# A change to a kernel

A Trainium2 kernel in raw Bass. Each change is traced through the code before it is run; then its result is given, and at the end why.

## The inputs

From the reference program:

~~~python
D_MODEL = 1024
BATCH = 1
SEQ = 128
DEPTH = 2
DEC_BATCH = 1
DEC_SEQ = 256
PAST_LEN = 128
GRID_W = 64
N_EVEN = (DEPTH + 1) // 2
N_ODD = DEPTH // 2
EPS = 1e-6
GN_EPS = 64e-5
ROPE_BASE = 10000.0
Q_BLOCK = 128
H_A = 4
DK_A = 64
DV_A = 128
ALPHA_RANK = 16
GATE_NORM = 16.0
CHUNK = 64
H_B = 8
N_B = 64
W_LORA = 64
A_LORA = 64
G_LORA = 128
H_C = 8
Q_RANK = 256
KV_RANK = 128
NOPE_C = 64
ROPE_C = 32
DV_C = 64
H_D = 4
DH_D = 64
DV_D = 128
N_EXPERTS = 16
N_GROUPS = 4
EXPERTS_PER_GROUP = N_EXPERTS // N_GROUPS
TOP_K = 2
D_FF_EXPERT = 512
MIX_WIDTH = H_A * DV_A + H_B * N_B
EVEN_SPLITS = (H_A * DK_A, H_A * DK_A, H_A * DV_A, H_A * DV_A, 2 * ALPHA_RANK,
               H_B * N_B, H_B * N_B, H_B * N_B, 2 * W_LORA, 2 * A_LORA, G_LORA)
ODD_SPLITS = (Q_RANK, KV_RANK, ROPE_C, H_D * 2 * DH_D, H_D * 2 * DH_D, H_D * DV_D)
EVEN_COLS = sum(EVEN_SPLITS)
ODD_COLS = sum(ODD_SPLITS)
kernel_name = 'hybrid_diffusion_prefix_trunk_step'
~~~

The reference program's inputs, by name, type and shape:

~~~text
x_prompt: float32 [1, 128, 1024]
x_sample: float32 [1, 256, 1024]
state_gla: float32 [1, 1, 2, 4, 64, 128]
state_rwkv: float32 [1, 1, 2, 8, 64, 64]
cache_mla_ckv: float32 [1, 1, 128, 128]
cache_mla_krope: float32 [1, 1, 128, 32]
cache_diff_k: float32 [1, 1, 4, 2, 128, 64]
cache_diff_v: float32 [1, 1, 4, 128, 128]
c: float32 [1, 1024]
c_ctx: float32 [1024]
norm_g: float32 [2, 2, 1024]
w_mod: float32 [2, 1024, 6144]
b_mod: float32 [2, 6144]
ev_w_in: float32 [1, 1024, 3488]
gla_a_up: float32 [1, 2, 16, 256]
gla_a_b: float32 [1, 2, 256]
gla_o_g: float32 [1, 128]
rw_w0: float32 [1, 2, 512]
rw_w2: float32 [1, 2, 64, 512]
rw_a0: float32 [1, 2, 512]
rw_a2: float32 [1, 2, 64, 512]
rw_g2: float32 [1, 128, 512]
rw_kk: float32 [1, 512]
rw_ka: float32 [1, 512]
rw_rk: float32 [1, 8, 64]
rw_gn_g: float32 [1, 512]
rw_gn_b: float32 [1, 512]
ev_w_out: float32 [1, 1024, 1024]
od_w_in: float32 [1, 1024, 1952]
mla_qa_g: float32 [1, 256]
mla_q_up: float32 [1, 256, 768]
mla_kva_g: float32 [1, 128]
mla_kv_up: float32 [1, 128, 1024]
mla_qn_g: float32 [1, 96]
mla_kn_g: float32 [1, 96]
diff_qn_g: float32 [1, 64]
diff_kn_g: float32 [1, 64]
diff_lam: float32 [1, 4, 64]
diff_subln_g: float32 [1, 128]
od_w_out: float32 [1, 1024, 1024]
moe_w_router: float32 [1024, 16]
moe_b_router: float32 [16]
moe_w_gate: float32 [2, 16, 1024, 512]
moe_w_up: float32 [2, 16, 1024, 512]
moe_w_down: float32 [2, 16, 512, 1024]
~~~

## The kernel

This version passes the check below. Parts that the changes do not touch are left out, as marked.

~~~python
import math
from contextlib import ExitStack
import concourse.bass as bass
from concourse import mybir
F32 = mybir.dt.float32
I32 = mybir.dt.int32
ALU = mybir.AluOpType
ACT = mybir.ActivationFunctionType
AX = mybir.AxisListType
P = 128
D = 1024
KD = D // P
TILES = 3
NTOK = TILES * P
CH = 64
EPS = 1e-6
GN_EPS = 64e-5
NE = 16
FF = 512
# ... lines 20 to 22 left out
EWL, EAA, EGL, EAL, EKB, ER, EQ, EK_, EVB, EV, EG, EVEN = 0, 128, 256, 384, 416, 928, 1440, 1696, 1952, 2464, 2976, 3488
OCQ, OCKV, OKR, OQD, OKD, OVD, ODD = 0, 256, 384, 416, 928, 1440, 1952
RW = math.exp(-0.5)
# ... lines 26 to 37 left out
GRP = 32
# ... lines 39 to 44 left out
FS = 384
# ... lines 46 to 74 left out
def build(nc, io, known):
    seen = {}
    count = {"pe": 0, "act": 0, "dve": 0, "pool": 0}
    with ExitStack() as ctx:
        def sb(name, cols, rows=P):
            return ctx.enter_context(nc.sbuf_tensor(name, [rows, cols], F32))
        sems = {}
        def sem(name):
            if name not in sems:
                sems[name] = ctx.enter_context(nc.semaphore(name))
            return sems[name]
        for e in count:
            sem(e)
        def tick(engine, *name):
            count[engine] += 1
            if name:
                seen[name] = (engine, count[engine])
            return sem(engine), 1
        def when(*name):
            engine, value = known.get(name, ("pe", 1)) if known is not None else ("pe", 1)
            if known and name not in known:
                raise KeyError(name)
            return sem(engine), value
# ... lines 98 to 105 left out
        PB = ctx.enter_context(nc.psum_tensor("PB", [P, 8, 512], F32))
# ... lines 107 to 115 left out
        small = sb("small", 256)
# ... lines 117 to 125 left out
        def C(name, lo=0, n=None):
            s, w = _C[name]
            return cst[:, s + lo:s + (w if n is None else lo + n)]
# ... lines 129 to 138 left out
        ident = C("ident")
# ... lines 140 to 148 left out
        E = take(2 * EVEN).rearrange("p (t n) -> p t n", t=2)
        rowsE = take(NROW_E)
        oG = take(2 * 512).rearrange("p (t n) -> p t n", t=2)
        yR = take(2 * 512).rearrange("p (t n) -> p t n", t=2)
        kkn = take(2 * 512).rearrange("p (t n) -> p t n", t=2)
        loT = take(2 * 512).rearrange("p (t j n) -> p t j n", t=2, j=4)
# ... lines 155 to 160 left out
        TQ = take(4 * 512)
        TT = TQ.rearrange("p (j a n) -> p j a n", j=4, a=4)
        RH, UU, WW = [TQ[:, 512 * n:512 * n + 512].rearrange("p (h n) -> p h n", h=8) for n in range(3)]
# ... lines 164 to 169 left out
        aup = take(512)
        w2 = take(512)
        a2 = take(512)
        tmpE = take(512), take(512)
        gla_gain = take(128)
        rw_gains = gate[:, 3 * D:4 * D]
        g2w = gate[:, 2 * D:2 * D + 512]
# ... lines 177 to 183 stand in the diff
        GT = spare[:, 1792:2304].rearrange("p (a h n) -> p a h n", a=2, h=4)
        att = spare[:, 2304:2560].rearrange("p (h n) -> p h n", h=4)
# ... lines 186 to 241 left out
        def R(rows, name, lo=0, n=None):
            s, w = _R[name]
            return rows[:, s + lo:s + (w if n is None else lo + n)]
        EARLY_MODS = 4
        mods_unit = {(0, 0): (0, 4), (0, 1): (0, 5), (1, 0): (0, 6), (1, 1): (0, 7), (1, 2): (0, 8), (1, 3): (0, 9)}
# ... lines 247 to 257 left out
        first, three = len(stream), EARLY_MODS + 7
# ... lines 259 to 286 left out
        half = NE // 2
# ... lines 288 to 303 left out
        units = [[(0, 0), (0, 1)], [(0, 0), (1, 1), (1, 0), (0, 1)]]
        block = ctx.enter_context(nc.Block())
        @block.sync
        def _(sp):
# ... lines 308 to 322 left out
            def experts(l):
# ... lines 324 to 340 left out
                sp.wait_ge(*when("rows", l))
# ... lines 342 to 346 left out
                with sp.If(n_extra > 0):
# ... lines 348 to 350 left out
                    with sp.Fori(0, NX) as i:
# ... lines 352 to 354 left out
                        sp.dma_start(xb[0:CAP, 0, :], Xd[bass.ds(i * CAP + XROW, CAP), :]).then_inc(X["rows"][0][0], 16)
# ... lines 356 to 364 left out
            for t in range(TILES):
                sp.dma_start(xv[:, t, :], io["x"][t]).then_inc(sem("ld_x"), 16)
            load(*stream[1])
            sp.dma_start(cst[:, :], io["consts"]).then_inc(sem("ld_const"), 16)
# ... lines 369 to 375 left out
            for t in range(TILES):
                sp.wait_ge(*when("x_moe", 1, t))
                sp.dma_start(io["y"][t], xv[:, t, :]).then_inc(sem("st_y"), 16)
            sp.wait_ge(sem("st_y"), TILES * 16)
        @block.gpsimd
        def _(pool):
            def dma(dst, src, name):
                pool.dma_start(dst, src).then_inc(sem(name), 16)
            dma(cols[:, :], io["cols"], "ld_cols")
            nc.gpsimd.memset(aup, 0.0).then_inc(*tick("pool", "aup0"))
            nc.gpsimd.memset(SG, 0.0).then_inc(*tick("pool", "SG0"))
            nc.gpsimd.memset(SR, 0.0).then_inc(*tick("pool", "SR0"))
# ... lines 388 to 394 stand in the diff
            dma(a2, io["rw_a2"], "ld_even")
            dma(g2w, io["rw_g2"], "ld_gain")
            dma(rw_gains, io["rows_gain"][0:1024].partition_broadcast(P), "ld_gain")
            dma(gla_gain, io["rows_gain"][1024:1152].partition_broadcast(P), "ld_gain")
# ... lines 399 to 402 left out
            def level_blocks(g, n, q, v, lvl):
# ... lines 404 to 413 left out
                if v == 1:
# ... lines 415 to 417 left out
                    nc.gpsimd.tensor_tensor(XT, bc(C("eye"), 1, 4), XT, ALU.subtract).then_inc(*tick("pool", "XT", *w, 0))
# ... lines 419 to 423 left out
            def gla_kept(g, n, d, step):
# ... lines 425 to 427 left out
                else:
                    pool.wait_ge(*when("g_dec", g, n))
# ... lines 430 to 433 left out
            def prep(g, n, a, name, i):
                pool.wait_ge(*when(name, g, n))
                k = tok[n % 2]
                rows = kkn[:, i, :] if a == 0 else E[:, i, ER:ER + 512]
                mul(k[:, a, :], k[:, a, :], rows, "tok" + name, g, n)
# ... lines 439 to 520 left out
        def _(pe):
            reader = [None] * 8
            def claim(b, *name):
                if reader[b] is not None:
                    pe.wait_ge(*when(*reader[b]))
                reader[b] = name
            def mm(out, lhsT, rhs, start=True, stop=True, **k):
                return nc.tensor.matmul(out, lhsT, rhs, start=start, stop=stop, **k)
# ... lines 529 to 533 left out
            def mod_rows(l, n, h, bank):
                w = slot[where[("modr", l, n)]]
                if h == 0:
                    chunk_landed("modr", l, n)
                    claim(bank, "mrow", l, n)
                for j in range(4):
                    ins = mm(PB[32 * j:32 * j + 32, bank, :], scTv[:, 4 * h + j, :], w[:, 4 * h + j, :], h == 0, h == 1)
                if h == 1:
                    ins.then_inc(*tick("pe", "modr", l, n))
            def mod_columns(l, n, bank, b, at=0):
                pe.wait_ge(*when("mrow", l, n))
                if at == 0:
                    claim(bank, "modT", l, n)
                reader[bank] = ("modT", l, n)
                for j in range(4):
                    ins = mm(PB[:, bank, at + 2 * j:at + 2 * j + 2], mrow[:, b, 128 * j:128 * j + 128], C("fold"))
                ins.then_inc(*tick("pe", "modp", l, n))
            def spread_gates(l, s, ns=range(4)):
                for n in ns:
# ... lines 553 to 555 left out
                    mm(PB[:, bank, :], C("ones"), diag[s][:, n, :]).then_inc(*tick("pe", "spread", l, s, n))
# ... lines 557 to 656 left out
            def gla_rates(g, i):
                pe.wait_ge(*when("loT", g, i))
# ... lines 659 to 662 left out
            def gla_sums(g, n):
                i, d = units[g][n]
                inc, rest = (C("le"), C("gt")) if d == 0 else (C("ge"), C("lt"))
                la = LA[:, i, 256 * d:256 * d + 256]
                pe.wait_ge(*when("la", g, i))
                claim(7, "g_exp", g, n)
                mm(PB[:, 7, 0:256], inc, la)
                mm(PB[:, 7, 256:512], rest, la).then_inc(*tick("pe", "gcum", g, n))
# ... lines 671 to 682 stand in the diff
                claim(7, "GT", g, n)
                for a in range(2):
                    for h in range(4):
                        ins = both(lambda c, r: mm(PB[r, 7, 256 * a + 64 * h:256 * a + 64 * h + 64], tg[r, a, 64 * h:64 * h + 64],
# ... lines 687 to 694 left out
            def gla_add(g, n, step):
                i, d = units[g][n]
                r = slice(64, 128) if (step, 1 - step)[d] else slice(0, 64)
                if step == 0:
                    pe.wait_ge(*when("gend", g, n))
                claim(7, "gS", g, n, step)
                for h in range(4):
                    for e in range(2):
                        ins = mm(PB[64 * e:64 * e + 64, 7, 128 * h:128 * h + 128], tg[r, 2, 64 * h:64 * h + 64],
                                 E[r, i, EV + 128 * h:EV + 128 * h + 128])
                ins.then_inc(*tick("pe", "gu", g, n, step))
            def gla_read(g, n, step):
                i, d = units[g][n]
                r = slice(64, 128) if (step, 1 - step)[d] else slice(0, 64)
                if step == 0:
                    pe.wait_ge(*when("gatt", g, n))
                    claim(6, "gout", g, n)
                    for h in range(4):
                        both(lambda c, r: mm(PB[r, 6, 128 * h:128 * h + 128], att[r, h, :], E[r, i, EV + 128 * h:EV + 128 * h + 128],
                                             h == 0, False, skip_group_check=True))
                else:
                    pe.wait_ge(*when("gS", g, n, 0))
                for h in range(4):
                    ins = mm(PB[r, 6, 128 * h:128 * h + 128], GT[r, 0, h, :], SG[r, d, h, :], False, h == 3, skip_group_check=True)
                ins.then_inc(*tick("pe", "gr", g, n, step))
            def both(op):
                for c in range(2):
                    ins = op(c, slice(64 * c, 64 * c + 64))
                return ins
# ... lines 724 to 738 stand in the diff
                claim(banks[0], "e_exc", *u)
                mm(PB[:, banks[0], :], exc, lw).then_inc(*tick("pe", "sum_exc", *u))
                claim(banks[1], "e_dec", *u)
                mm(PB[:, banks[1], :], inc, lw).then_inc(*tick("pe", "sum_inc", *u))
            def turns(g, n):
# ... lines 744 to 747 left out
                for j in range(4):
                    claim(TURN[j], "TT", g, n, j)
                    for a in range(4):
                        ins = tp(PB[:, TURN[j], 128 * a:128 * a + 128], k[:, a, 128 * j:128 * j + 128])
                    ins.then_inc(*tick("pe", "tT", g, n, j))
            def gram(g, n):
# ... lines 754 to 760 stand in the diff
                        T = TT[:, 2 * q + jj, :, :]
                        for a in range(2):
                            for b in range(2):
                                k = slice(64 * b, 64 * b + 64)
                                ins = both(lambda c, r: mm(PB[r, first + b, 256 * jj + 128 * a:256 * jj + 128 * a + 128],
# ... lines 766 to 777 stand in the diff
                    ins = both(lambda c, r: mm(PB[r, bank, at + 64 * m:at + 64 * m + 64], left[r, 4 * q + m, :],
                                               right[r, 4 * q + m, :]))
# ... lines 780 to 782 left out
            def masked(h, a, ar):
                at = 256 * (h // 2 % 2) + 128 * a + 64 * ar
                return G4[:, 2 * (h // 4) + h % 2, at:at + 64]
            def levels(g, n, last):
                i, d = units[g][n]
                def between(q):
                    if q == 0:
                        for p in range(2):
                            pe.wait_ge(*when("G", g, n, p))
                        claim(6, "RH", g, n)
                        for h in range(8):
# ... lines 794 to 808 stand in the diff
                        gla_att(g, n)
                        gla_add(g, n, 0)
                        if not last:
# ... lines 812 to 823 stand in the diff
                        pe.wait_ge(*when("XT", g, n, q, v - 1))
# ... lines 825 to 830 left out
            def solve(g, n):
                i, d = units[g][n]
                k = tok[n % 2]
                for q in range(2):
# ... lines 835 to 841 left out
                    pe.wait_ge(*when("RH", g, n))
                    claim(4 + q, "U", g, n, q)
                    product(4 + q, 0, q, XT8, RH).then_inc(*tick("pe", "uu", g, n, q))
                claim(2, "S", g, n, 1)
                claim(3, "Y", g, n)
                for h in range(8):
                    both(lambda c, r: mm(PB[64 - 64 * c:128 - 64 * c, 2, 64 * h:64 * h + 64], k[r, 3, 64 * h:64 * h + 64],
# ... lines 849 to 858 stand in the diff
                    for h in range(4 * q, 4 * q + 4):
                        both(lambda c, r: mm(PB[r, 1, 64 * h:64 * h + 64], WW[r, place(h), :], k[r, 2, 64 * h:64 * h + 64]))
# ... lines 861 to 867 stand in the diff
                        both(lambda c, r: mm(PB[64 - 64 * c:128 - 64 * c, 2, 64 * h:64 * h + 64], k[r, 2, 64 * h:64 * h + 64],
# ... lines 869 to 875 stand in the diff
                r = slice(64 * c, 64 * c + 64)
# ... lines 877 to 887 left out
                out.then_inc(*tick("pe", "yy", g, n, step))
# ... lines 889 to 893 left out
            def even_gate(g, i, bank, *reads):
                pe.wait_ge(sem("ld_gain"), 48)
                claim(bank, *reads)
                mm(PB[:, bank, :], loT[:, i, 2, :], g2w).then_inc(*tick("pe", "gm", g, i))
# ... lines 898 to 935 left out
            def rows_T(L, i, c, b):
                pe.wait_ge(*loads_of(L, L["rows"][0][b], L["rows"][1], i, c))
# ... lines 938 to 943 left out
            def strips(bank, stat, cap, w, lo, hi, start, stop):
                rows = [stat[:, GRP * s:GRP * s + GRP] for s in range(cap // GRP)]
# ... lines 946 to 954 left out
            def gate_up(L, i, c, b, cap):
# ... lines 956 to 959 left out
                first = FS if cap == CAP else FF // 2
# ... lines 961 to 993 left out
            def experts(l):
                L = base_loop[l]
                def banks_free(*banks):
                    for b in banks:
                        if reader[b] is not None:
                            pe.wait_ge(*when(*reader[b]))
# ... lines 1000 to 1079 left out
            def attend():
                units = [(t, m) for t in range(TILES) for m in range(16)]
# ... lines 1082 to 1179 left out
            for g, tiles in enumerate(((0,), (1, 2))):
                for t in tiles:
                    for b in range(2):
                        pe.wait_ge(*when("hT", 0, 0, t, b))
                def ahead(n):
# ... lines 1185 to 1191 stand in the diff
                    if n == 1:
                        for i in range(len(tiles)):
# ... lines 1194 to 1222 left out
                for n in range(len(units[g])):
                    last = n + 1 == len(units[g])
# ... lines 1225 to 1254 left out
        def _(act):
# ... lines 1256 to 1258 left out
            def fn(out, in_, f, *name, **k):
                step(nc.scalar.activation(out, in_, f, **k), *name)
# ... lines 1261 to 1291 left out
            def modulated(l, s, tiles=range(TILES)):
                for t in tiles:
                    act.wait_ge(*when("xnT", l, s, t, 1))
                    cond = 0 if t == 0 else 1
                    for k in range(4, 8):
                        fn(hTv[:, k, t * P:(t + 1) * P], PB[:, 7, 128 * (k - 4):128 * (k - 4) + 128], ACT.Identity,
                           *(("hT", l, s, t, 1) if k == 7 else ()), scale=mulAv[:, l, s, k, cond:cond + 1],
                           bias=modTv[:, l, 24 * s + k, cond:cond + 1])
# ... lines 1300 to 1383 left out
            def mod_row(l, n, bank, b):
                act.wait_ge(*when("modr", l, n))
                fn(mrow[:, b, :], PB[:, bank, :], ACT.Copy, "mrow", l, n)
# ... lines 1387 to 1393 left out
            def gla_sums(g, n):
                s = 1.0 / 16
                act.wait_ge(*when("gcum", g, n))
                if n:
                    act.wait_ge(*when("gu", g, n - 1, 1))
                fn(tg[:, 0, :], PB[:, 7, 0:256], ACT.Exp, scale=s, bias=C("bias", 7, 1))
                fn(tg[:, 1, :], PB[:, 7, 0:256], ACT.Exp, scale=-s)
                fn(tg[:, 2, :], PB[:, 7, 256:512], ACT.Exp, "g_exp", g, n, scale=s)
            def totals(g, n):
# ... lines 1403 to 1412 stand in the diff
                    act.wait_ge(*when("gr", g, n - 1, 1))
                fn(GT.rearrange("p a h n -> p (a h n)"), PB[:, 7, :], ACT.Copy, "GT", g, n)
            def prep(g, n, part, banks):
                u, k, d = (g, n), tok[n % 2], units[g][n][1]
                if part == 0:
                    act.wait_ge(*when("zw", *u))
                    if n:
                        act.wait_ge(*when("totals", g, n - 1))
                    fn(tmpE[0], PB[:, banks[0], :], ACT.Tanh, "lw", *u, scale=0.5)
                    act.wait_ge(*when("za", *u))
                    if n:
                        act.wait_ge(*when("tokm", g, n - 1))
                    fn(tmpE[1], PB[:, banks[1], :], ACT.Tanh, "aa", *u, scale=0.5)
                elif part == 1:
                    act.wait_ge(*when("sum_exc", *u))
                    if n > 1:
                        act.wait_ge(*when("uu", g, n - 2, 1))
                    fn(k[:, 0, :], PB[:, banks[0], :], ACT.Exp, "e_exc", *u, scale=-RW / 2, bias=C("bias", 3 * d, 1))
                    act.wait_ge(*when("sum_inc", *u))
                    fn(k[:, 1, :], PB[:, banks[1], :], ACT.Exp, "e_inc", *u, scale=-RW / 2, bias=C("bias", 3 * d + 2, 1))
                else:
                    act.wait_ge(*when("rates", *u))
                    fn(tmpE[1], PB[:, banks[1], :], ACT.Exp, "e_dec", *u, scale=RW / 2, bias=C("bias", 3 * d + 1, 1))
            def turns(g, n):
                for j in (0, 2):
                    act.wait_ge(*when("tT", g, n, j))
                    fn(TT[:, j, :, :].rearrange("p a n -> p (a n)"), PB[:, TURN[j], :], ACT.Copy, "TT", g, n, j)
# ... lines 1440 to 1445 stand in the diff
                        fn(set_of(T18, q), PB[:, q, 0:256], ACT.Copy, "T1", g, n, q, v)
# ... lines 1447 to 1458 stand in the diff
                            silu_gate(1, 0)
# ... lines 1460 to 1462 left out
                    if v == 4 and not last:
# ... lines 1464 to 1473 stand in the diff
            def gla_root(g, i):
# ... lines 1475 to 1478 left out
            def rows_copy(L, i, c, b):
                act.wait_ge(*steps_of(L, "xT_p", i, c))
                act.wait_ge(*steps_of(L, "gu", i, c - L["k"]))
                nc.scalar.activation(xT[:, b, 0:4 * CAP], PB[:, 0, 0:4 * CAP], ACT.Copy).then_inc(L["S"]["xT_a"], 1)
# ... lines 1483 to 1487 left out
            def store(L, i, c, b, row, cap):
# ... lines 1489 to 1491 left out
                nc.scalar.activation(yb[:, b, 0:n], PB[:, 6, 0:n], ACT.Copy).then_inc(L["S"]["y_a"], 1)
                act.wait_ge(*steps_of(L, "y_a", i, c))
                act.wait_ge(*steps_of(L, "y_v", i, c))
                act.dma_start(Yd[row, 0:2 * n], yb[0:cap, b, 0:2 * n]).then_inc(L["stores"][0][b], 16)
# ... lines 1496 to 1503 left out
            def experts(l):
                L = base_loop[l]
                rows_copy(L, None, 0, 0)
                nc.scalar.activation(xT[:, 0, 4 * CAP:8 * CAP], PB[:, 1, 0:4 * CAP], ACT.Copy).then_inc(L["S"]["xT_v"], 1)
# ... lines 1508 to 1553 left out
            for g, tiles in enumerate(((0,), (1, 2))):
# ... lines 1555 to 1586 left out
                    gla_rates(g, i)
                if g == 0:
# ... lines 1589 to 1598 stand in the diff
                end("act", f"units{g}")
            act.wait_ge(*when("gm", 1, 0))
# ... lines 1601 to 1605 left out
            for l in range(2):
                if l == 1:
# ... lines 1608 to 1619 left out
                    for u in range(16, 48):
# ... lines 1621 to 1632 left out
                        scale = (96 if m < 8 else 64) ** -0.5
                        fn(prob[:, u % 2, 0:n], PB[:, SCORES[u % 4], 0:n], ACT.Exp, "prob", u,
                           bias=small[:, 64 + u % 4:65 + u % 4], scale=scale, accum_out=small[:, 240 + u % 4:241 + u % 4])
# ... lines 1636 to 1668 left out
        def _(dve):
# ... lines 1670 to 1673 left out
            def tt(out, a, b, op, *name):
                step(V.tensor_tensor(out, a, b, op), *name)
# ... lines 1676 to 1680 left out
            def cp(out, a, *name):
                step(V.tensor_copy(out, a), *name)
# ... lines 1683 to 1689 left out
            def mod_chunk(l, n, bank, at=0):
                dve.wait_ge(*when("modp", l, n))
                tt(modTv[:, l, 4 * n:4 * n + 4, :], PB[:, bank, at:at + 8].rearrange("p (j c) -> p j c", c=2),
                   bc(cols[:, COL_BM + 48 * l + 4 * n:COL_BM + 48 * l + 4 * n + 4], 2, 2), ALU.add, "modT", l, n)
                for s in range(2):
                    if n == 6 * s + 3:
                        ng = bc(cols[:, COL_NG + 8 * (2 * l + s):COL_NG + 8 * (2 * l + s) + 8], 2, 2)
                        stt(mulAv[:, l, s, :, :], modTv[:, l, 24 * s + 8:24 * s + 16, :], 1.0, ng, ALU.add, ALU.mult,
                            "mulA", l, s)
# ... lines 1699 to 1769 left out
            def gla_state(g, n, step):
                d = units[g][n][1]
                dve.wait_ge(*when("kept", g, n, step))
                dve.wait_ge(*when("gu", g, n, step))
                if step:
                    dve.wait_ge(*when("gr", g, n, 1))
# ... lines 1776 to 1788 stand in the diff
                if part == 0:
                    dve.wait_ge(*when("aa", *u))
                    if n > 1:
                        dve.wait_ge(*when("ms", g, n - 2, 0))
                    stt(k[:, 2, :], tmpE[1], 1.0, kkn[:, i, :], ALU.add, ALU.mult)
                elif part == 1:
                    stt(k[:, 3, :], tmpE[1], -1.0, R(rowsE, "rw_ka"), ALU.add, ALU.mult, "rates", *u)
                elif part == 2:
                    stt(k[:, 3, :], k[:, 3, :], 2.0, E[:, i, EKB:EKB + 512], ALU.add, ALU.mult)
                elif part == 3:
                    dve.wait_ge(*when("e_dec", *u))
                    tt(k[:, 2, :], k[:, 2, :], tmpE[1], ALU.mult)
                    tt(k[:, 3, :], k[:, 3, :], tmpE[1], ALU.mult, "tokm", *u)
                else:
                    dve.wait_ge(*when("e_exc", *u))
                    tt(k[:, 0, :], k[:, 0, :], kkn[:, i, :], ALU.mult, "toke_exc", *u)
                    dve.wait_ge(*when("e_inc", *u))
                    tt(k[:, 1, :], k[:, 1, :], E[:, i, ER:ER + 512], ALU.mult, "toke_inc", *u)
            def turns(g, n):
                for j in (1, 3):
                    dve.wait_ge(*when("tT", g, n, j))
                    cp(TT[:, j, :, :].rearrange("p a n -> p (a n)"), PB[:, TURN[j], :], "TT", g, n, j)
            def gram(g, n):
# ... lines 1812 to 1818 stand in the diff
                           PB[:, first + b, :].rearrange("p (x n) -> p x n", x=4), bc(tri, 1, 4), ALU.mult,
                           *(("G", g, n, q) if b else ()))
# ... lines 1821 to 1827 stand in the diff
                for v in range(1, 6):
                    if v == 4:
                        gla_att(g, n)
                    for q in range(2):
# ... lines 1832 to 1835 left out
                               ALU.subtract, "X", g, n, q, v)
                        dve.wait_ge(*when("dxt", g, n, q, v))
# ... lines 1838 to 1844 stand in the diff
                        if v == 1:
# ... lines 1846 to 1851 left out
                            rwkv_scaled(1, 1, tmpE[1])
# ... lines 1853 to 1862 stand in the diff
                i, d = units[g][n]
                c = (step, 1 - step)[d]
                r = slice(64 - 64 * c, 128 - 64 * c)
                new = SM if step == 0 else SR
# ... lines 1867 to 1878 stand in the diff
                red(v, h8(tmp, 4))
                ts(v, v, 1.0 / 128, EPS, ALU.mult, ALU.add, "var", "og", g, i)
# ... lines 1881 to 1946 left out
            def route(l):
# ... lines 1948 to 1952 left out
                rank, f0, f1, gw, row, ge = w(48), w(48), w(48), w(48), w(48), w(48)
# ... lines 1954 to 1985 left out
                place = v16(PB[:, 3, 0:48])
# ... lines 1987 to 2039 left out
                V.tensor_copy(xT[:, b, 4 * CAP:8 * CAP], PB[:, 1, 0:4 * CAP]).then_inc(L["S"]["xT_v"], 1)
# ... lines 2041 to 2044 left out
                V.tensor_tensor(hid[:, b, 0:n], sil[:, b, 0:n], PB[:, 4 + b, 0:n], ALU.mult).then_inc(L["S"]["hid"], 1)
# ... lines 2046 to 2048 left out
                V.tensor_copy(hidT[:, b, 0:KF * cap], PB[:, 0, 0:KF * cap]).then_inc(L["S"]["hT_v"], 1)
# ... lines 2050 to 2053 left out
                V.tensor_copy(yb[:, b, n:2 * n], PB[:, 7, 0:n]).then_inc(L["S"]["y_v"], 1)
# ... lines 2055 to 2307 left out
            for g, tiles in enumerate(((0,), (1, 2))):
                if g == 0:
                    step(V.memset(loT[32:64, :, 3, :], 1.0))
# ... lines 2311 to 2317 stand in the diff
                    if g and n == 0:
# ... lines 2319 to 2347 left out
                first = [i not in [k for k, d in units[g][:n]] for n, (i, d) in enumerate(units[g])]
                for n in range(len(units[g])):
                    turns(g, n)
                    if n:
# ... lines 2352 to 2361 stand in the diff
                    dve.wait_ge(*when("state_out_p"))
                    cp(stg, PB[:, 0, :].rearrange("p (h n) -> p h n", h=8), "state_out")
                    cp(small[:, 72:73], small[:, 70:71], "state_out_T")
# ... lines 2365 to 2395 left out
def constants():
# ... lines 2397 to 2409 left out
    row, col = np.arange(P)[:, None] % CH, np.arange(CH)[None, :]
# ... lines 2411 to 2431 left out
    for kind, dim in (("c", 32), ("d", 64)):
        half = dim // 2
# ... lines 2434 to 2443 left out
def layout(i):
# ... lines 2445 to 2453 left out
    a["x"] = np.concatenate([i["x_prompt"].reshape(1, P, D), i["x_sample"].reshape(2, P, D)], 0)
    cc = np.stack([column(i["c_ctx"]), column(i["c"][0])], 2).reshape(P, 16)
    a["cols"] = np.concatenate([cc, column(i["norm_g"].reshape(-1)), column(i["b_mod"].reshape(-1))], 1)
# ... lines 2457 to 2462 stand in the diff
        for m, n in enumerate(("moe_w_gate", "moe_w_up")):
            a[f"w_moe{l}{m}"] = i[n][l].reshape(NE, KD, P, FF).transpose(0, 2, 1, 3).reshape(NE, P, CHUNK)
# ... lines 2465 to 2471 stand in the diff
    a["b_router"] = i["moe_b_router"]
# ... lines 2473 to 2479 stand in the diff
    a["mla_q_up"] = i["mla_q_up"][0]
    a["mla_kv_up"] = i["mla_kv_up"][0]
# ... lines 2482 to 2486 left out
def program(nc, shapes, known):
    io = {n: nc.dram_tensor(f"in_{n}", s, F32, kind="ExternalInput").ap() for n, s in shapes.items()}
    for n, s in _OUTS.items():
        io[n] = nc.dram_tensor(f"out_{n}", s, F32, kind="ExternalOutput").ap()
# ... lines 2491 to 2506 left out
~~~

## The check

Each version is built for the chip and then run in the instruction-level simulator with its race detector on. The run must end, and the outputs must be finite and agree with the reference within bounds. A version can fail by a data race, a semaphore race, a deadlock, NaN or inf, wrong values, a read of memory that it has not written, or a refusal by the build. The simulator fills memory that was never written with NaN and refuses most reads of bytes that still belong to an earlier tile.

## Change 1, to the kernel above

~~~diff
--- before.py
+++ after.py
@@ -177,7 +177,8 @@
         stg = G4[:, 0, :].rearrange("p (h n) -> p h n", h=8)
         def place(h):
             return 4 * (h // 4) + 2 * (h % 2) + h // 2 % 2
-        BIAS, TURN = 33, (0, 1, 4, 5)
+        TURN = (0, 1, 4, 5)
+        BIAS = [(33, 65), (64, 34)]
         spare = ring[:, 2 * CHUNK:3 * CHUNK]
         LA = spare[:, 0:1024].rearrange("p (t n) -> p t n", t=2)
         tg = spare[:, 1024:1792].rearrange("p (a n) -> p a n", a=3)
@@ -388,7 +389,8 @@
             pool.wait_ge(w_land[where["modr", 0, 2]], landed["modr", 0, 2])
             dma(rowsE, io["rows_even"].partition_broadcast(P), "ld_even")
             pool.wait_ge(*when("aup0"))
-            dma(aup[32:37, :], io["rows_bias"], "ld_even")
+            dma(aup[32:35, :], io["rows_bias"][0:3], "ld_even")
+            dma(aup[64:66, :], io["rows_bias"][3:5], "ld_even")
             for d in range(2):
                 dma(aup[16 * d:16 * d + 16, 256 * d:256 * d + 256], io["gla_a_up"][d], "ld_even")
             dma(w2, io["rw_w2"], "ld_even")
@@ -671,12 +673,13 @@
             def totals(g, n):
                 i, d = units[g][n]
                 la, lw = LA[:, i, 256 * d:256 * d + 256], tmpE[0]
-                claim(6, "e_wc", g, n)
+                pe.wait_ge(*when("la", g, i))
+                claim(2, "e_wc", g, n)
                 for h in range(8):
-                    both(lambda c, r: mm(PB[64 - 64 * c:128 - 64 * c, 6, 16 + h:17 + h], lw[r, 64 * h:64 * h + 64], C("ones")[r, 0:1]))
+                    both(lambda c, r: mm(PB[64 - 64 * c:128 - 64 * c, 2, 16 + h:17 + h], lw[r, 64 * h:64 * h + 64], C("ones")[r, 0:1]))
                 for h in range(4):
                     for e in range(2):
-                        ins = mm(PB[64 * e:64 * e + 64, 6, 2 * h:2 * h + 2], la[:, 64 * h:64 * h + 64], C("half"))
+                        ins = mm(PB[64 * e:64 * e + 64, 2, 2 * h:2 * h + 2], la[:, 64 * h:64 * h + 64], C("half"))
                 ins.then_inc(*tick("pe", "totals", g, n))
             def gla_turn(g, n):
                 pe.wait_ge(*when("gqk", g, n))
@@ -724,15 +727,18 @@
             def prep(g, n, part, banks):
                 i, d = units[g][n]
                 u = (g, n)
-                r = slice(64 * d, 64 * d + 64)
                 inc, exc = (C("le"), C("lt")) if d == 0 else (C("ge"), C("gt"))
                 if part == 0:
                     pe.wait_ge(*when("loT", g, i))
-                    for m, (w, bank) in enumerate(((w2, banks[0]), (a2, banks[1]))):
-                        claim(bank, ("lw", "aa")[m], *u)
-                        row = BIAS + 2 * m + d
-                        mm(PB[:, bank, :], ident[:, row:row + 1].broadcast_to([P, P]), aup, True, False)
-                        mm(PB[:, bank, :], loT[r, i, m, :], w[r, :], False, True).then_inc(*tick("pe", ("zw", "za")[m], *u))
+                    claim(banks[0], "lw", *u)
+                    claim(banks[1], "aa", *u)
+                    rows = [slice(64 * d, 64 * d + 64), slice(64 - 64 * d, 128 - 64 * d)]
+                    for m, bank in enumerate(banks):
+                        row = BIAS[d][m]
+                        mm(PB[:, bank, :], ident[rows[m], row:row + 1].broadcast_to([64, P]), aup[rows[m], :], True, False)
+                    for m, (w, bank) in enumerate(zip((w2, a2), banks)):
+                        mm(PB[:, bank, :], loT[rows[m], i, m, :], w[rows[m], :], False, True)\
+                            .then_inc(*tick("pe", ("zw", "za")[m], *u))
                     return
                 lw = tmpE[0]
                 pe.wait_ge(*when("lw", *u))
@@ -754,7 +760,7 @@
                 for q in range(2):
                     for j in (2 * q, 2 * q + 1):
                         pe.wait_ge(*when("TT", g, n, j))
-                    first, low = ((6, 0), (4, 2))[q]
+                    first, low = (6, 4)[q], 256 * q
                     for b in range(2):
                         claim(first + b, "G", g, n, q)
                     for jj in range(2):
@@ -766,12 +772,14 @@
                                                            T[k, 2 + a, r], T[k, 0:2, r]))
                     ins.then_inc(*tick("pe", "gram", g, n, q))
                     for b in range(2):
-                        claim(low + b, "L0", g, n, q)
+                        if q == 0:
+                            claim(b, "L0", g, n, 0)
+                        reader[b] = ("L0", g, n, q)
                     for jj in range(2):
                         T = TT[:, 2 * q + jj, :, :]
                         for b in range(2):
                             k = slice(64 * b, 64 * b + 64)
-                            ins = both(lambda c, r: mm(PB[r, low + b, 64 * jj:64 * jj + 64], T[k, 0, r], T[k, 2, r]))
+                            ins = both(lambda c, r: mm(PB[r, b, low + 64 * jj:low + 64 * jj + 64], T[k, 0, r], T[k, 2, r]))
                     ins.then_inc(*tick("pe", "gramL", g, n, q))
             def product(bank, at, q, left, right):
                 for m in range(4):
@@ -794,15 +802,10 @@
                             ins = both(lambda c, r: mm(PB[r, 6, 64 * place(h):64 * place(h) + 64], masked(h, 1, 0)[r, :],
                                                        values(i, h)[r, :]))
                         ins.then_inc(*tick("pe", "rh", g, n))
-                        gla_sums(g, n)
-                        for h in range(2):
-                            mod_rows(*mods_unit[g, n], h, 2)
-                    if q == 1:
-                        totals(g, n)
+                    if q == 1 and not last:
+                        prep(g, n + 1, 0, (2, 3))
                     if q == 2:
-                        mod_columns(*mods_unit[g, n], 3, 0)
-                        if not last:
-                            prep(g, n + 1, 0, (2, 3))
+                        mod_columns(*mods_unit[g, n], 6, 0)
                     if q == 3:
                         gla_turn(g, n)
                     if q == 5:
@@ -812,12 +815,18 @@
                             prep(g, n + 1, 1, (2, 3))
                     if q == 7:
                         gla_read(g, n, 0)
+                totals(g, n)
+                mod_rows(*mods_unit[g, n], 0, 3)
                 for v in range(1, 6):
                     for q in range(2):
                         pe.wait_ge(*when("X", g, n, q, v - 1))
                         pe.wait_ge(*when("LJ", g, n, q, v))
-                        claim(q, "T1", g, n, q, v)
+                        if v > 1:
+                            claim(q, "T1", g, n, q, v)
                         product(q, 0, q, LJ8, X8).then_inc(*tick("pe", "t1", g, n, q, v))
+                        if (v, q) == (1, 0):
+                            mod_rows(*mods_unit[g, n], 1, 3)
+                            gla_sums(g, n)
                     between(2 * v - 2)
                     for q in range(2):
                         pe.wait_ge(*when("T1", g, n, q, v))
@@ -849,10 +858,12 @@
                                          values(i, h)[r, :], h == 0, False, skip_group_check=True))
                     both(lambda c, r: mm(PB[r, 3, 64 * h:64 * h + 64], masked(h, 1, 1)[r, :], values(i, h)[r, :], h == 0, False,
                                          skip_group_check=True))
+                gla_add(g, n, 1)
                 claim(0, "QT", g, n)
                 for h in range(8):
                     both(lambda c, r: mm(PB[r, 0, 64 * h:64 * h + 64], k[r, 1, 64 * h:64 * h + 64], ident[r, r], h == 0, False,
                                          skip_group_check=True))
+                gla_read(g, n, 1)
                 claim(1, "MT", g, n)
                 for q in range(2):
                     pe.wait_ge(*when("W", g, n, q))
@@ -861,7 +872,6 @@
                         ins = both(lambda c, r: mm(PB[r, 0, 64 * h:64 * h + 64], WW[r, place(h), :], masked(h, 0, 1)[r, :], False,
                                                    h == 7, skip_group_check=True))
                 ins.then_inc(*tick("pe", "maps", g, n))
-                gla_add(g, n, 1)
                 for q in range(2):
                     pe.wait_ge(*when("U", g, n, q))
                     for h in range(4 * q, 4 * q + 4):
@@ -869,7 +879,6 @@
                                              UU[r, place(h), :], False, False, skip_group_check=True))
                         both(lambda c, r: mm(PB[r, 3, 64 * h:64 * h + 64], masked(h, 0, 1)[r, :], UU[r, place(h), :], False, False,
                                              skip_group_check=True))
-                gla_read(g, n, 1)
             def chain(g, n, step):
                 i, d = units[g][n]
                 c = (step, 1 - step)[d]
@@ -1185,7 +1194,7 @@
                     if (g, n) == (0, 0):
                         norm(0, 0, (1, 2))
                     if (g, n) == (0, 3):
-                        pe.wait_ge(sem("ld_even"), 16 * 6)
+                        pe.wait_ge(sem("ld_even"), 16 * 7)
                     if g and n == 1:
                         even_mixed_T(0, 0, 0)
                         mods_beside(n)
@@ -1403,10 +1412,10 @@
                 act.wait_ge(*when("totals", g, n))
                 if n:
                     act.wait_ge(*when("kept", g, n - 1, 1))
-                fn(small[:, 16:24], PB[:, 6, 0:8], ACT.Exp, "g_dec", g, n, scale=1.0 / 16)
+                fn(small[:, 16:24], PB[:, 2, 0:8], ACT.Exp, "g_dec", g, n, scale=1.0 / 16)
                 if n:
                     act.wait_ge(*when("S", g, n - 1, 1))
-                fn(small[:, 32:40], PB[:, 6, 16:24], ACT.Exp, "e_wc", g, n, scale=-RW / 2, bias=C("bias", 6, 1))
+                fn(small[:, 32:40], PB[:, 2, 16:24], ACT.Exp, "e_wc", g, n, scale=-RW / 2, bias=C("bias", 6, 1))
             def gla_turn(g, n):
                 act.wait_ge(*when("gT", g, n))
                 if n:
@@ -1440,6 +1449,7 @@
             def set_of(ap, q):
                 return ap[:, 4 * q:4 * q + 4, :].rearrange("p h n -> p (h n)")
             def levels(g, n, last):
+                totals(g, n)
                 for v in range(1, 6):
                     for q in range(2):
                         act.wait_ge(*when("t1", g, n, q, v))
@@ -1447,12 +1457,10 @@
                     if v == 1:
                         act.wait_ge(*when("rh", g, n))
                         fn(RH.rearrange("p h n -> p (h n)"), PB[:, 6, :], ACT.Copy, "RH", g, n, scale=-1.0)
+                        mod_row(*mods_unit[g, n], 3, 0)
                         gla_sums(g, n)
-                        mod_row(*mods_unit[g, n], 2, 0)
-                    if v == 2:
-                        totals(g, n)
-                        if not last:
-                            prep(g, n + 1, 0, (2, 3))
+                    if v == 2 and not last:
+                        prep(g, n + 1, 0, (2, 3))
                     if v == 3:
                         gla_turn(g, n)
                         if g and last:
@@ -1464,10 +1472,16 @@
                         prep(g, n + 1, 1, (2, 3))
                     if v == 5 and not last:
                         prep(g, n + 1, 2, (2, 3))
-            def solve(g, n):
+            def chain_out(g, n):
+                act.wait_ge(*when("yy", g, n, 1))
+                fn(yR[:, units[g][n][0], :], PB[:, 3, :], ACT.Copy, "Y", g, n)
+            def solve(g, n, first):
                 for q in range(2):
                     act.wait_ge(*when("ww", g, n, q))
                     fn(set_of(WW, q), PB[:, q, 0:256], ACT.Copy, "W", g, n, q, scale=-1.0)
+                if first[n]:
+                    act.wait_ge(*when("gr", g, n, 1))
+                    fn(oG[:, units[g][n][0], :], PB[:, 6, :], ACT.Copy, "gout", g, n)
                 act.wait_ge(*when("maps", g, n))
                 fn(QT.rearrange("p h n -> p (h n)"), PB[:, 0, :], ACT.Copy, "QT", g, n)
             known_n = {"norm": TILES, "kk": 8, "oy": 8, "dd": 4}
@@ -1589,10 +1603,13 @@
                     act.wait_ge(*when("zeros"))
                     act.dma_start(Xd.rearrange("(b p) d -> p b d", p=80), bc(zeros[0:80, :], 1, ROWS // 80))\
                         .then_inc(sem("xd_zero"), 16)
+                first = [i not in [k for k, d in units[g][:n]] for n, (i, d) in enumerate(units[g])]
                 for n in range(len(units[g])):
                     turns(g, n)
+                    if n and first[n - 1]:
+                        chain_out(g, n - 1)
                     levels(g, n, n + 1 == len(units[g]))
-                    solve(g, n)
+                    solve(g, n, first)
                     if g == 0 and n == 0:
                         act.dma_start(Yd[XROW:ROWS, :].rearrange("(b p) d -> p b d", p=CAP), bc(zeros[0:CAP, :], 1, NX))\
                             .then_inc(sem("xd_zero"), 16)
@@ -1776,13 +1793,10 @@
                 else:
                     dve.wait_ge(*when("gr", g, n, 0))
                 tt(SG[:, d, :, :], kept, PB[:, 7, :].rearrange("p (h n) -> p h n", h=4), ALU.add, "gS", g, n, step)
-            def gla_out(g, n, first):
+            def gla_out(g, n):
                 i = units[g][n][0]
                 dve.wait_ge(*when("gr", g, n, 1))
-                if first:
-                    cp(oG[:, i, :], PB[:, 6, :], "gout", g, n)
-                else:
-                    tt(oG[:, i, :], oG[:, i, :], PB[:, 6, :], ALU.add, "gout", g, n)
+                tt(oG[:, i, :], oG[:, i, :], PB[:, 6, :], ALU.add, "gout", g, n)
             def prep(g, n, part):
                 i, d = units[g][n]
                 u, k = (g, n), tok[n % 2]
@@ -1812,7 +1826,7 @@
                 d = units[g][n][1]
                 tri, lvl_t = (C("tri0"), C("lvl1")) if d == 0 else (C("tri1"), C("lvl0"))
                 for q in range(2):
-                    first, low = ((6, 0), (4, 2))[q]
+                    first, low = (6, 4)[q], 256 * q
                     dve.wait_ge(*when("gram", g, n, q))
                     for b in range(2):
                         tt(G4[:, 2 * q + b, :].rearrange("p (x n) -> p x n", x=4),
@@ -1821,7 +1835,7 @@
                     dve.wait_ge(*when("gramL", g, n, q))
                     X = X8[:, 4 * q:4 * q + 4, :]
                     tt(X.rearrange("p (b j) n -> p b j n", b=2),
-                       PB[:, low:low + 2, 0:128].rearrange("p b (j n) -> p b j n", j=2),
+                       PB[:, 0:2, low:low + 128].rearrange("p b (j n) -> p b j n", j=2),
                        bc(bc(lvl_t[:, 0:64], 1, 2), 1, 2), ALU.mult, "L0", g, n, q)
                     tt(X, bc(C("eye"), 1, 4), X, ALU.subtract, "X", g, n, q, 0)
             def levels(g, n, last):
@@ -1838,7 +1852,7 @@
                         tt(XT8[:, m4, :], XT8[:, m4, :], PB[:, 4 + q, 0:256].rearrange("p (h n) -> p h n", h=4),
                            ALU.subtract, "XT", g, n, q, v)
                     if v == 1:
-                        mod_chunk(*mods_unit[g, n], 3)
+                        mod_chunk(*mods_unit[g, n], 6)
                     if v > 2 and not last:
                         prep(g, n + 1, v - 3)
                     if g and last:
@@ -1853,10 +1867,13 @@
                 gla_state(g, n, 0)
                 if not last:
                     prep(g, n + 1, 3)
-            def solve(g, n):
+            def solve(g, n, first):
                 for q in range(2):
                     dve.wait_ge(*when("uu", g, n, q))
                     cp(UU[:, 4 * q:4 * q + 4, :].rearrange("p h n -> p (h n)"), PB[:, 4 + q, 0:256], "U", g, n, q)
+                gla_state(g, n, 1)
+                if not first:
+                    gla_out(g, n)
                 dve.wait_ge(*when("maps", g, n))
                 tt(MT, bc(C("eye"), 1, 8), PB[:, 1, :].rearrange("p (h n) -> p h n", h=8), ALU.add, "MT", g, n)
             def chain(g, n, step, first):
@@ -1867,12 +1884,9 @@
                 wc = small[:, 32:40]
                 dve.wait_ge(*when("ms", g, n, step))
                 tt(new[r, :, :], PB[r, 2, :].rearrange("p (h n) -> p h n", h=8), bc(wc[r, :], 2, 64), ALU.mult, "S", g, n, step)
-                if step:
+                if step and not first:
                     dve.wait_ge(*when("yy", g, n, 1))
-                    if first:
-                        cp(yR[:, i, :], PB[:, 3, :], "Y", g, n)
-                    else:
-                        tt(yR[:, i, :], yR[:, i, :], PB[:, 3, :], ALU.add, "Y", g, n)
+                    tt(yR[:, i, :], yR[:, i, :], PB[:, 3, :], ALU.add, "Y", g, n)
             def gla_squares(g, i, tmp):
                 o, v = oG[:, i, :], small[:, 40:44]
                 tt(tmp, o, o, ALU.mult)
@@ -2311,7 +2325,7 @@
                 def ahead(n):
                     if (g, n) == (0, 0):
                         modulated(0, 0, (1, 2))
-                        dve.wait_ge(sem("ld_even"), 16 * 6)
+                        dve.wait_ge(sem("ld_even"), 16 * 7)
                     if g and n in (1, 2, 3):
                         for ln in mods_chunk[n - 1]:
                             mod_chunk(*ln, {1: 4, 2: 4, 3: 7}[n])
@@ -2352,10 +2366,8 @@
                         chain(g, n - 1, 1, first[n - 1])
                     gram(g, n)
                     levels(g, n, n + 1 == len(units[g]))
-                    solve(g, n)
+                    solve(g, n, first[n])
                     chain(g, n, 0, first[n])
-                    gla_state(g, n, 1)
-                    gla_out(g, n, first[n])
                 chain(g, n, 1, first[n])
                 end("dve", f"units{g}")
                 if g == 0:
@@ -2457,6 +2469,7 @@
     a["w_mod"] = np.stack([blocks(i["w_mod"][l]) for l in range(2)])
     q, k, v, g, al, r, kb, vb, wl, aa, gl = np.split(i["ev_w_in"][0], np.cumsum(
         [256, 256, 512, 512, 32, 512, 512, 512, 128, 128]), 1)
+    aa = np.concatenate([aa[:, 64:], aa[:, :64]], 1)
     ev_in = np.concatenate([wl, aa, gl, al, kb, r, q, k, vb, v, g], 1)
     a["w_mix"] = np.concatenate([blocks(w) for w in (ev_in, i["ev_w_out"][0], i["od_w_in"][0], i["od_w_out"][0])])
     for l in range(2):
@@ -2465,7 +2478,8 @@
         a[f"w_moe{l}2"] = i["moe_w_down"][l].reshape(NE, KF, P, D).transpose(0, 2, 1, 3).reshape(NE, P, CHUNK)
     a["rows_even"] = np.concatenate([i[n].reshape(-1) for n in (
         "rw_kk", "rw_ka", "rw_rk")])
-    a["rows_bias"] = np.concatenate([i[n].reshape(-1, 512) for n in ("gla_a_b", "rw_w0", "rw_a0")])
+    w0, a0 = i["rw_w0"][0], i["rw_a0"][0]
+    a["rows_bias"] = np.concatenate([i["gla_a_b"].reshape(1, 512), w0[0:1], a0[1:2], w0[1:2], a0[0:1]])
     a["rows_gain"] = np.concatenate([i[n].reshape(-1) for n in ("rw_gn_g", "rw_gn_b", "gla_o_g")])
     a["rows_odd"] = np.concatenate([i[n].reshape(-1) for n in (
         "mla_qa_g", "mla_kva_g", "mla_qn_g", "mla_kn_g", "diff_qn_g", "diff_kn_g", "diff_lam", "diff_subln_g")])
@@ -2473,7 +2487,7 @@
     a["w_router"] = i["moe_w_router"].reshape(KD, P, NE).transpose(1, 0, 2).reshape(P, KD * NE)
     a["gla_a_up"] = i["gla_a_up"][0]
     a["rw_w2"] = i["rw_w2"].reshape(P, 512)
-    a["rw_a2"] = i["rw_a2"].reshape(P, 512)
+    a["rw_a2"] = i["rw_a2"][0][::-1].reshape(P, 512)
     a["rw_g2"] = i["rw_g2"][0]
     a["state_gla"] = i["state_gla"][0, 0]
     a["state_rwkv"] = i["state_rwkv"][0, 0]
~~~

### Trace

1. Hunks in order.
- `TURN` is unchanged. `BIAS` becomes `[(33, 65), (64, 34)]`.
- Pool: two bias DMAs, into `aup[32:35]` and `aup[64:66]`, on `ld_even`.
- PE `totals`: bank 6 to bank 2, plus a wait on `la`.
- PE `prep` part 0: K=64 bias matmuls, both claims first.
- PE `gram`: L0 moves from banks 0,1 / 2,3 to banks 0,1 at column 256q, with no claim for q=1.
- PE `between`/`levels`: `totals` and half of `mod_rows` (bank 3) come before v=1. The other half and `gla_sums` follow t1(1,0). `mod_columns` uses bank 6. The T1 claim applies only for v>1.
- PE `solve`: `gla_add(1)` and `gla_read(1)` move earlier.
- `ld_even` thresholds go from 6 to 7.
- ACT: `totals` first, `mod_row` from bank 3, new `chain_out` and `gout` copies.
- DVE: `gla_out` and Y only when not first, L0 addresses, `mod_chunk` on bank 6, `gla_state(1)` before MT.
- Host: `aa`, `rw_a2` and `rows_bias` reordered.

2. Are the biases right? The host rows are gla, w0[0], a0[1], w0[1], a0[0], so they land on `aup` rows 32, 33, 34, 64, 65. For d=0, rows are 0:64 and 64:128, selecting row 33 (w0[0]) and row 65 (a0[0]). For d=1, rows are 64:128 and 0:64, selecting 64 (w0[1]) and 34 (a0[1]). `aa` is swapped and `rw_a2` is reversed, so direction 0 sits in partitions 64:128 of both. All five match. Rows without data are zero from the `aup` memset, which precedes the DMAs through `when("aup0")`.

3. Is the count right? rowsE, two bias pieces, two `gla_a_up`, w2 and a2 make 7 DMAs. Both printed waits use `16 * 7`, the full total.

4. Do the K=64 tiles collide in `prep`? Bank banks[0] receives only rows[0] matmuls and banks[1] only rows[1]. The Trainium skill (PSUM) flags different row tiles writing one bank; here the row tiles go to different banks. Each start/stop pair stays in its own bank, so the accumulation is intact.

5. Bank 2, `totals`. `claim(2, "e_wc", g, n)` waits for the earlier reader, S(n-1,1) for n>0. ACT computes g_dec and e_wc at the head of `levels`, waiting for S(n-1,1), which DVE issues before gram(n). The next user is `claim(banks[0], "lw")` in prep(n+1), or `claim(2, "S", g, n, 1)` on the last unit; both wait e_wc. Through "ms" this also orders DVE's read of small[:,32:40]. lw is rewritten only after `when("totals", g, n - 1)`.

6. Bank 3, `mod_rows`. h=0 claims it and waits Y(n-1), which ACT `chain_out` or DVE chain(n-1,1) ticks before its own levels(n). Between h=0 and h=1 PE writes only bank 0, so no start clears bank 3. prep(n+1) then waits mrow. ACT reaches mrow after T1(1) and RH, and between(0) supplies rh first. No cycle.

7. Bank 6: G(0), RH, modT, gatt, gout. `mod_columns` claims 6 after RH, and DVE's `mod_chunk` at v=1 waits modp. PE reaches between(2) needing X(v=1), which DVE wrote before `mod_chunk`. The later `claim(6, "gatt", g, n)` waits modT, and `claim(6, "gout", g, n)` waits gatt. Bank 7: `gla_sums` waits G(0), and g_exp, GT, gS follow by claims.

8. oG and yR across engines. g=0, n=0: ACT writes oG[:,0]. PE's `claim(6, "G")` for n=1 waits gout(0), and DVE's add at n=1 waits gr(0,1,1), so it is ordered. yR is ordered the same way through claim(3) and yy(1,1). For g=1 the last writer of each tile is again DVE.

9. `gla_state(1)` before MT waits kept(1), gu(1), gr(1). PE ticks gu and gr before maps. The Pool body that issues kept(1) is left out, so its place is unverified. PE's `gla_add(1)` waits gS(0), issued at the end of DVE levels. No printed cycle.

10. Now `gram`. For q=0 PE claims 0 and 1, writes columns 0:128 of both, and ticks gramL(0). DVE then executes two G multiplies and the L0(0) read of `PB[:, 0:2, 0:128]`. Does PE wait for that read before q=1 writes the same banks at 256:384? The q=1 waits are TT 2 and 3 plus `claim(4 + b, "G")`, whose readers are TT(2) and TT(3). The only claim on banks 0 and 1 is under `if q == 0:`, and the next line merely overwrites `reader[b]`. Nothing waits L0(0).

11. How likely is real overlap? After gram(0), DVE runs two 512-column PSUM reads before L0(0). PE meanwhile runs the q=1 gram matmuls, 16 with N=128, then writes banks 0 and 1 through partitions 0:64 and 64:128. DVE reads all 128 partitions, so every quadrant is shared. The Trainium skill (PSUM) says a TensorE write and a VectorE read in one bank and quadrant collide even at disjoint columns, and must be guarded by bank and quadrant, not by address.

12. A second place: v=1. t1(1,0) writes bank 0 columns 0:256 after X(0,0) and LJ(0,1). X(0,0) covers L0(0) but precedes L0(1), which reads banks 0 and 1 at 256:384. With `if v > 1:` no claim waits L0(1). LJ's producer is left out. The bytes are disjoint, the banks are not. Later in v=1 the claim for X waits L0(1), and T1(v=1) was already awaited explicitly, so that part holds.

13. Does the passing code already allow this? `mod_columns` with at>0 also skips the claim, so a write at column 8 could meet a DVE read at column 0. No caller passes `at`, so this shows neither overlap nor tolerance. It does leave some chance that only bytes are compared.

14. Weighing: bias layout, counts, `totals`, bank 3, bank 6 and the moved copies all close on printed waits. What stays open is the shared L0 bank: PE's gramL(1) write against DVE's L0(0) read, unordered on every unit from the first, then t1(1,0) against L0(1). Bytes never overlap, so values would stay right if only bytes were compared. By bank it is a conflict, and the forecast is a PSUM bank race in the first `gram`.

Verdict before the run: it fails with a data race (chance of passing: 46 in 100).

### Result

The version failed with a data race.

~~~text
PsumBankConflict: PSUM bank conflict (core 0): DVE READ(PB) and the earlier PE WRITE(PB) both use PSUM bank 0, partitions 0-31, and nothing orders them: the earlier instruction is PE instruction #201 and engine DVE is only synchronized with PE instructions through #180.
Prior Instruction I-1281 :  PE Matmult out=[dt.float32@PB_set+320:[[4096, 64], [1, 64]]] in=[dt.float32@arena_set+22096:[[27272, 64], [1, 64]], dt.float32@arena_set+21840:[[27272, 64], [1, 64]]] start_tensor_calc=True stop_tensor_calc=True tile_size=(64, 64) tile_position=(0, 0) 
Current Instruction I-12339 : DVE TensorTensor wait:S[pe]>=33 out=[dt.float32@arena_set+22352:[[27272, 128], [1, 256]]] in=[dt.float32@PB_set:[[4096, 128], [512, 2], [1, 128]], dt.float32@cst_set+1026:[[2269, 128], [0, 2], [0, 2], [1, 64]]] op=AluOpType.mult  update:S[dve]++1
~~~

## Trying a fix

Step 10 found it: the PE write at `PB_set+320` is q=1's `low + 64 * jj` with jj=1, bank 0; the DVE read at `PB_set` is L0(0), synchronized through #180, before #201. Both banks need claims for q=1; step 12's guarded T1 claim is the same slip.

~~~diff
--- before.py
+++ after.py
@@ -773,7 +773,5 @@
                     ins.then_inc(*tick("pe", "gram", g, n, q))
                     for b in range(2):
-                        if q == 0:
-                            claim(b, "L0", g, n, 0)
-                        reader[b] = ("L0", g, n, q)
+                        claim(b, "L0", g, n, q)
                     for jj in range(2):
                         T = TT[:, 2 * q + jj, :, :]
@@ -822,6 +820,5 @@
                         pe.wait_ge(*when("X", g, n, q, v - 1))
                         pe.wait_ge(*when("LJ", g, n, q, v))
-                        if v > 1:
-                            claim(q, "T1", g, n, q, v)
+                        claim(q, "T1", g, n, q, v)
                         product(q, 0, q, LJ8, X8).then_inc(*tick("pe", "t1", g, n, q, v))
                         if (v, q) == (1, 0):
~~~

PE now waits L0(0) before gramL(1) writes banks 0 and 1, and L0(1) before t1(1,0). DVE reaches L0(0) from gram(0) and gramL(0), and L0(1) from gram(1) and gramL(1), all issued by PE before the wait, so no cycle follows. The L0 packing stays. The remaining risk is a second fault in the moved `totals`, `gla_state` or ACT copies, whose Pool partners are left out; passing is more likely than not. Chance of passing: 75 in 100.

The patched version passed the check.

The run confirms that, with both claims, the patched version passes the race detector and the output comparison; it was not run on a chip. The patch cures the fault and keeps L0 packed in banks 0 and 1. It gives up the overlap of PE's q=1 L0 products with DVE's q=0 L0 read. No run tested the restored T1 claim alone, so whether step 12's guarded claim was a second fault, as the try took it to be, stays open.

## Why change 1 failed

Two engines that use one PSUM bank and quadrant have to be ordered, even at disjoint columns; the message and the Trainium skill (PSUM) agree. Before the change, `((6, 0), (4, 2))[q]` put the halves in different banks, with a claim for each q. On a chip, overlapping accesses would raise PSUM_COLLISION, status 1004, and give the reader wrong data.

The trace in hindsight. The forecast was right, although the stated chance of passing, 46 in 100, was close to even. Step 10 decided it with the pair that the message names, and step 11 supplied the bank and quadrant rule.

The result settles the doubt in step 13: the checker compares banks, not bytes alone. The `mod_columns` case there drew no conflict in the patched run: no caller passes `at`, so it never arises. Step 9 left the Pool body's place unverified; the patched version passed with those moves in it, so no fault showed there.

Step 12's pair, t1(1,0) against L0(1) in bank 0, has no claim in the failing version's printed lines, and the message does not name it. The patched version waits for L0(1) there through the unconditional `claim(q, "T1", g, n, q, v)`. Whether LJ already ordered the pair cannot be read from the printed lines.

To carry over. When a change packs two PSUM results into the same bank at different columns, check that the second TensorE write is ordered against the other engine's read of the first, before it or after it, wherever the two share a quadrant. A helper's recorded reader that is overwritten without a wait orders nothing.
